# A change to a kernel

A Trainium2 kernel in raw Bass. Each change is traced through the code before it is run; then its result is given, and at the end why.

## The inputs

From the reference program:

~~~python
D_MODEL = 1024
BATCH = 1
SEQ = 256
DEPTH = 1
N_MIXERS = 3
N_LAYERS_A = len(range(0, DEPTH, N_MIXERS))
N_LAYERS_B = len(range(1, DEPTH, N_MIXERS))
N_LAYERS_C = len(range(2, DEPTH, N_MIXERS))
DEEPNORM_ALPHA = (2.0 * DEPTH) ** 0.25
DEEPNORM_BETA = (8.0 * DEPTH) ** -0.25
LN_EPS = 1e-5
A_HEADS = 8
A_HEAD_DIM = D_MODEL // A_HEADS
MOBA_BLOCK = 256
MOBA_TOPK = 3
MOBA_Q_CHUNK = 16
REL_BUCKETS = 32
REL_MAX_DIST = 128
B_GROUPS = 8
B_WIDTH = 2 * D_MODEL
B_CHUNK = 128
C_HEADS = 4
C_KEY_DIM = D_MODEL // 2
C_VAL_DIM = D_MODEL
C_DK = C_KEY_DIM // C_HEADS
C_DV = C_VAL_DIM // C_HEADS
C_GATE_RANK = 16
C_GATE_NORMALIZER = 16.0
C_CHUNK = 64
C_IN_WIDTH = 2 * C_KEY_DIM + 2 * C_VAL_DIM + C_GATE_RANK
N_EXPERTS = 32
TOP_K = 4
D_EXPERT = D_MODEL
SWIGLU_LIMIT = 7.0
SWIGLU_ALPHA = 1.702
MOE_ROW_BLOCK = 128
DEPTH_2 = 2
N_HEADS = 16
HEAD_DIM = D_MODEL // N_HEADS
D_FF = ((8 * D_MODEL // 3 + 127) // 128) * 128
CONV_WIDTH = 3
Q_BLOCK = 128
N_MIXERS_2 = 2
def setup_inputs(seed=0):
    out = dict(first_inputs(seed))
    for name, value in second_inputs(seed + 1).items():
        if name != "x":
            out[name + "_2"] = value
    return out
def setup_inputs(seed=0):
    import zlib
    import numpy as np
    out = dict(_drawn_inputs(seed))
    spreads = {}
    factors = {'moe_b_router': 2.914,
     'moe_b_gate_up': 8.0,
     'moe_b_down': 8.0,
     'g_mix_post_2': 2.725,
     'g_ffn_post_2': 2.899,
     'b_conv_2': 7.984}
    for name, (base, spread) in spreads.items():
        noise = np.random.default_rng([zlib.crc32(name.encode()), seed]).standard_normal(out[name].shape)
        drawn = base * np.exp(spread * noise) if base else spread * noise
        out[name] = __import__('jax').numpy.asarray(drawn.astype(out[name].dtype))
    for name, factor in factors.items():
        out[name] = (out[name] * factor).astype(out[name].dtype)
    return out
~~~

## The kernel

This version passes the check below. Parts that the changes do not touch are left out, as marked.

~~~python
from contextlib import ExitStack
import numpy as np
import concourse.bass as bass
from concourse import mybir
F32 = mybir.dt.float32
BF16 = mybir.dt.bfloat16
I32 = mybir.dt.int32
ALU = mybir.AluOpType
ACT = mybir.ActivationFunctionType
AX_X = mybir.AxisListType.X
P = 128
T = 256
TT = T // P
D = 1024
KD = D // P
HALF = 512
# ... lines 17 to 23 left out
F = 2816
FT = F // P
BUCKETS = 32
MAX_DIST = 128
ALPHA = 2.0 ** 0.25
LN_EPS = 1e-5
RMS_EPS = 1e-6
# ... lines 31 to 33 left out
MODW = 6 * D
MB = 384
NMB = MODW // MB
R_WO, R_ACC, R_STREAM, R_GTG1, R_BMOD = 0, 8192, 14336, 20480, 22528
SLOT = 2048
GU_SLOTS, DN_SLOTS = 8, 4
SLOTS = GU_SLOTS + DN_SLOTS
# ... lines 41 to 47 left out
def block_kernel(nc, a, out):
    with ExitStack() as ctx:
        def sb(name, shape, dt=F32):
            return ctx.enter_context(nc.sbuf_tensor(name, shape, dt))
        def sem(name):
            return ctx.enter_context(nc.semaphore(name))
        ds = bass.ds
        R = sb("big", [P, SLOTS * SLOT])
        G = sb("group_weights", [P, 2, 3 * D])
        XA = sb("x_rows", [P, TT, D])
        YB = sb("y_rows", [P, TT, D])
        XT = sb("x_cols", [P, KD, T])
        OT = sb("att_cols", [P, KD, T])
        SC = sb("scratch", [P, 8192])
        LNC = sb("ln_consts", [P, 2, D])
        GTG0 = sb("gate_gain0", [P, 2, D])
        ident = sb("ident", [P, P])
        ones = sb("ones", [P, P])
# ... lines 66 to 78 stand in the diff
        gsc = sb("scale_cols", [P, 2, 16])
        wfg = sb("w_fg", [P, KD, 16])
        st = sb("stats", [P, 48])
        items_i = sb("items", [1, NIT + 1], I32)
        PS = ctx.enter_context(nc.psum_tensor("ps", [P, 8, HALF], F32))
        wo_r = R[:, R_WO:R_WO + 8 * D].rearrange("p (k n) -> p k n", k=KD)
        macc = R[:, R_ACC:R_ACC + MODW]
        mstream = [R[:, R_STREAM + s * KD * MB:R_STREAM + (s + 1) * KD * MB].rearrange("p (k n) -> p k n", k=KD)
                   for s in range(2)]
        gtg = [GTG0[:, :, :], R[:, R_GTG1:R_GTG1 + 2 * D].rearrange("p (a n) -> p a n", a=2)]
        bmod_rows = R[:, R_BMOD:R_BMOD + 2 * D].rearrange("p (a n) -> p a n", a=2)
# ... lines 90 to 136 left out
        junk = [part(2048 + 1024 * s, 1024) for s in range(2)]
        ssq = st[:, 0:2]
        rstd = st[:, 2:4]
        mhalf = st[:, 4:6]
        nmx = st[:, 6:10]
        psum_l = st[:, 10:14]
        mv = st[:, 14:18].rearrange("p (t v) -> p t v", t=2)
        bst = st[:, 18:42].rearrange("p (t h v) -> p t h v", t=2, h=2)
        tmp2 = st[:, 42:44]
# ... lines 146 to 165 left out
        vec_ready = sem("vec_ready")
        cond_ready = sem("cond_ready")
# ... lines 168 to 174 stand in the diff
        xn_ready = sem("xn_ready")
        ssq_ready = sem("ssq_ready")
        var_ready = sem("var_ready")
        rstd_ready = sem("rstd_ready")
# ... lines 179 to 192 left out
        lnp_ready = sem("lnp_ready")
        sp_ready = sem("sp_ready")
# ... lines 195 to 206 stand in the diff
        y_read = sem("y_read")
        x_updated = sem("x_updated")
# ... lines 209 to 214 left out
        ew = [sem(f"expert_w{s}") for s in range(SLOTS)]
# ... lines 216 to 235 left out
        fgu_done = sem("fgu_done")
        cv_ready = sem("cv_ready")
# ... lines 238 to 243 stand in the diff
        cum_done = sem("cum_done")
        ncum_ready = sem("ncum_ready")
        ncum_written = sem("ncum_written")
        ncum_loaded = sem("ncum_loaded")
        out_stored = sem("out_stored")
        def bank(b, n=HALF, rows=slice(0, P), at=0):
            return PS[rows, b, at:at + n]
        def banks(b, n):
            return PS[:, :, :].rearrange("p b n -> p (b n)")[:, b * HALF:b * HALF + n]
# ... lines 253 to 260 left out
        def _(sp):
            def att_weights(p, g, half, s):
                src = rows_of(w_qkv[p]).rearrange("p k (c n) -> p k c n", c=3)
                for c in range(3):
                    sp.dma_start(G[:, s, c * D:(c + 1) * D].rearrange("p (k n) -> p k n", k=KD),
                                 src[:, :, c, ds(g * P, P)]).then_inc(att_w[s], 16)
            def mod_block(p, m, s):
                sp.dma_start(mstream[s], rows_of(a["w_mod_2"][p])[:, :, ds(m * MB, MB)]).then_inc(mod_w[s], 16)
            def attention_loads(p):
                att_weights(p, 0, 0, 0)
                if p == 2:
                    sp.wait_ge(fgu_done, FT)
                    sp.wait_ge(fdn_done, FT)
                att_weights(p, 1, 0, 1)
                if p == 1:
                    sp.wait_ge(ew_used, n_items * SLOTS)
                if p < 2:
# ... lines 278 to 288 stand in the diff
                        sp.wait_ge(qkv_done, i * 2 + (NG * p + s - 1))
# ... lines 290 to 296 stand in the diff
            def ffn_weights(L, j, s):
                for c, name in enumerate(("w_ffn_gate_2", "w_ffn_up_2")):
                    sp.dma_start(G[:, s, c * D:(c + 1) * D].rearrange("p (k n) -> p k n", k=KD),
                                 rows_of(a[name][L])[:, :, ds(j * P, P)]).then_inc(ffn_w[s], 16)
            def ffn_down(L, j, s):
                sp.dma_start(G[:, s, 2 * D:3 * D], a["w_ffn_down_2"][L][ds(j * P, P), :]).then_inc(ffn_dw[s], 16)
            def ffn_loads(L):
                for s in range(2):
                    sp.wait_ge(qkv_done, NG * (L + 1) + NG - 1 + s)
                    ffn_weights(L, s, s)
                    ffn_down(L, s, s)
                with sp.Fori(1, FT // 2) as i:
                    for s in range(2):
                        sp.wait_ge(fgu_done, i * 2 + (FT * L + s - 1))
                        ffn_weights(L, i * 2 + s, s)
                        sp.wait_ge(fdn_done, i * 2 + (FT * L + s - 1))
                        ffn_down(L, i * 2 + s, s)
            def expert_slot(e, s):
                if s < GU_SLOTS:
                    src = a["moe_w_gate_up"][0, ds(e, 1)].rearrange("a (k p) n -> p (a k) n", p=P)[:, s, :]
                    sp.dma_start(slot[s], src).then_inc(ew[s], 16)
                else:
                    d = s - GU_SLOTS
                    src = a["moe_w_down"][0, ds(e, 1)].rearrange("a (k p) n -> p (a k) n", p=P)[:, 2 * d:2 * d + 2, :]
                    sp.dma_start(slot[s].rearrange("p (k n) -> p k n", k=2), src).then_inc(ew[s], 16)
            sp.dma_start(XA[:, :, :], x_rows).then_inc(x_loaded, 16)
            attention_loads(0)
# ... lines 324 to 333 stand in the diff
            sp.wait_ge(items_ready, 1)
            n_items = sp.value_load(items_i[0:1, NIT:NIT + 1], min_val=E, max_val=E + MAX_EXTRA)
            with sp.Fori(1, n_items) as i:
                e = sp.value_load(items_i[0:1, ds(i, 1)], min_val=0, max_val=E - 1)
                for s in range(SLOTS):
                    sp.wait_ge(ew_used, i * SLOTS + (s + 1 - SLOTS))
                    expert_slot(e, s)
            attention_loads(1)
            ffn_loads(0)
            sp.wait_ge(fgu_done, FT - 1)
# ... lines 344 to 352 stand in the diff
                pool.memset(t[:, :], inside)
                pool.drain()
                pool.affine_select(out=t[:, :], in_=t[:, :], compare_op=op, fill=outside, base=0,
                                   pattern=[[pattern, P]], channel_multiplier=mult)
            triangle(ident, 0.0, 1.0, -1, 1, ALU.not_equal)
            triangle(ltri, 1.0, 0.0, -1, 1, ALU.is_ge)
            triangle(ustr, 1.0, 0.0, 1, -1, ALU.is_gt)
            triangle(uinc, 1.0, 0.0, 1, -1, ALU.is_ge)
            triangle(identb, 0.0, 1.0, -1, 1, ALU.not_equal)
# ... lines 362 to 392 stand in the diff
                    else:
                        pe.wait_ge(xn_ready, TT * (k - 1) + t + 1)
                    for c in range(KD):
                        last = pe.transpose(PS[:, c // 2, (c % 2) * T + t * P:(c % 2) * T + (t + 1) * P],
                                            src[:, t, c * P:(c + 1) * P], ident[:, :])
                        if t == TT - 1 and c % 2:
                            last.then_inc(xt_turned, 1)
            def qkv(p, g, half, s):
                pe.wait_ge(att_w[s], half * 48 + (48 * (NG // 2) * p + 48))
                if not (p == 0 and isinstance(g, int) and g == 0):
                    pe.wait_ge(v_evac, g + NG * p)
                w = G[:, s, :].rearrange("p (c k n) -> p c k n", c=3, k=KD)
                for c, (b, at) in enumerate(((0, 0), (1, 0), (0, T))):
                    dst = bank(b, T, at=at)
                    for k in range(KD):
# ... lines 408 to 455 left out
            def values(p, g, s):
# ... lines 457 to 467 left out
                else:
                    for h in range(2):
                        r = slice(HD2 * h, HD2 * (h + 1))
                        mm(bank(6, T, r), V[:, s, 0, r], PT[:, h * T:(h + 1) * T], start=True, stop=False,
                           skip_group_check=True)
# ... lines 473 to 488 stand in the diff
                        decay_sums(g - 1)
# ... lines 490 to 536 stand in the diff
            def feed_forward(L):
                def gate_up(j, jh, s):
                    pe.wait_ge(ffn_w[s], jh * 32 + (32 * (FT // 2) * L + 32))
                    if not (L == 0 and isinstance(j, int) and j < 2):
                        pe.wait_ge(fact_ready, j + (FT * L - 1))
                    w = G[:, s, 0:2 * D].rearrange("p (c k n) -> p c k n", c=2, k=KD)
                    for c in range(2):
                        for k in range(KD):
                            last = mm(bank(4 + s, T, at=c * T), w[:, c, k, :], XT[:, k, :],
                                      start=(k == 0), stop=(k == KD - 1))
                    last.then_inc(fgu_done, 1)
                def down(j, jh, s, first=False, end=False):
                    pe.wait_ge(ffn_dw[s], jh * 16 + (16 * (FT // 2) * L + 16))
                    pe.wait_ge(fact_ready, j + (FT * L + 1))
                    for t in range(TT):
                        for n in range(2):
# ... lines 553 to 558 stand in the diff
                down(0, 0, 0, first=True)
                with pe.Fori(1, FT // 2) as i:
# ... lines 561 to 564 left out
                down(FT - 1, FT // 2 - 1, 1, end=True)
# ... lines 566 to 664 left out
            def forget_gates():
# ... lines 666 to 675 left out
                mm(bank(7, P, slice(0, 16), at=P), lf[:, 0, :], ones[:, :], start=True, stop=False)
# ... lines 677 to 680 left out
            for L in range(2):
                pe.transpose(bank(4, 64, at=L * 256), vrow[0:64, L, 0:P], ident[0:64, 0:64])
                last = pe.transpose(bank(4, 88, at=L * 256 + 64), vrow[0:88, L, P:2 * P], ident[0:88, 0:88])
            last.then_inc(vec_turned, 1)
            pe.wait_ge(silu_ready, 1)
            pe.transpose(bank(6, 8), vrow[0:8, 0, 2 * P:3 * P], ident[0:8, 0:8]).then_inc(cond_turned, 1)
            turn_rows(0)
# ... lines 688 to 694 stand in the diff
            routing()
            experts()
            for L in range(2):
                turn_rows(2 + 2 * L)
                wait_columns(2 + 2 * L)
# ... lines 700 to 707 stand in the diff
                feed_forward(L)
        @blk.scalar
        def _(act):
            fn = act.activation
# ... lines 712 to 724 left out
            act.dma_start(LNC[:, 0, :], bcast(a["ln_g"][0, 0])).then_inc(lnc_loaded, 16)
            act.dma_start(LNC[:, 1, :], bcast(a["ln_b"][0, 0])).then_inc(lnc_loaded, 16)
            def modulation_rows(p):
                act.dma_start(bmod_rows[:, :, :], bcast(a["b_mod_2"][p].rearrange("(c n) -> c n", n=D)[2:6:3, :]))\
                   .then_inc(modvec_loaded, 16)
                act.dma_start(gtg[p][:, 0, :], bcast(a["g_mix_post_2"][p])).then_inc(modvec_loaded, 16)
                act.dma_start(gtg[p][:, 1, :], bcast(a["g_ffn_post_2"][p])).then_inc(modvec_loaded, 16)
            modulation_rows(0)
            act.wait_ge(vrow_loaded, 16 * 11)
            fn(vrow[0:8, 0, 2 * P:3 * P], vrow[0:8, 0, 2 * P:3 * P], ACT.Silu).then_inc(silu_ready, 1)
            act.wait_ge(bias_row_ready, 1)
            act.dma_start(bias_d, bias_row.unsqueeze(1).to_broadcast([8, P, 384])).then_inc(bias_written, 16)
            act.wait_ge(bias_written, 16)
            act.dma_start(bias_tiles, bass.AP(tensor=bias_d.tensor, offset=P - 1, ap=[[383, P], [P * 384, 8], [1, T]]))\
               .then_inc(bias_loaded, 16)
            def columns(k, scale=None, shift=None):
                for c in (0, 1, 4, 5):
                    act.wait_ge(xt_turned, 4 * k + c // 2 + 1)
                    src = PS[:, c // 2, (c % 2) * T:(c % 2 + 1) * T]
                    if scale is None:
                        last = fn(XT[:, c, :], src, ACT.Copy)
                    else:
                        last = fn(XT[:, c, :], src, ACT.Identity, bias=shift[:, c:c + 1], scale=scale[:, c:c + 1])
                last.then_inc(xt_act, 1)
            def evacuate(p, g):
                act.wait_ge(qkv_done, g + (NG * p + 1))
                if p == 1:
                    for h in range(2):
                        r = slice(HD2 * h, HD2 * (h + 1))
                        fn(qab[r, h, :], PS[r, 0, 0:T], ACT.Copy, scale=HD2 ** -0.5)
                else:
                    fn(qab[:, 0, :], PS[:, 0, 0:T], ACT.Copy, scale=(P if p == 0 else HD2) ** -0.5)
                fn(vT, PS[:, 0, T:2 * T], ACT.Copy).then_inc(qv_evac, 1)
            def softplus_tail(g):
# ... lines 759 to 763 left out
                fn(Ssb, Ssb, ACT.Ln, bias=1.0).then_inc(lnp_ready, 1)
            def weights_from_sums(g):
                act.wait_ge(r_done, g + 1)
                fn(PT, banks(2, 768), ACT.Exp, scale=-1.0).then_inc(at_ready, 1)
            def softmax_exp(p, g):
                act.wait_ge(max_ready, g + (NG * (p // 2) + 1))
                segs = ((0, T), (T, P)) if p == 0 else ((0, T), (T, T), (512, P), (640, P))
                for n, (lo, w) in enumerate(segs):
                    last = fn(Pr[:, lo:lo + w], Ssb[:, lo:lo + w], ACT.Exp, bias=nmx[:, n:n + 1],
                              accum_out=psum_l[:, n:n + 1])
                last.then_inc(exp_ready, 1)
            def turned_probs(p, g):
# ... lines 776 to 784 stand in the diff
                    if p == 1:
# ... lines 786 to 799 stand in the diff
                    step(p, g, False)
                if p == 1:
# ... lines 802 to 811 stand in the diff
            act.dma_start(br, bcast(a["moe_b_router"][0])).then_inc(small_loaded, 16)
            act.wait_ge(rt_dve, 1)
# ... lines 814 to 820 stand in the diff
            n_items = act.value_load(items_i[0:1, NIT:NIT + 1], min_val=E, max_val=E + MAX_EXTRA)
            def gathered(j):
                act.wait_ge(gat_mm, j + 1)
                fn(xe, bank(6), ACT.Copy).then_inc(xe_ev, 1)
            act.wait_ge(zero_ready, 1)
            fn(psum_l[:, 0:1], ident[:, 0:1], ACT.Copy).then_inc(y_ev, 1)
            fn(psum_l[:, 1:2], ident[:, 0:1], ACT.Copy).then_inc(selT_ev, 1)
            gathered(0)
            with act.Fori(0, n_items) as i:
                act.wait_ge(ew_used, i * SLOTS + GU_SLOTS)
                fn(hsb, banks(0, D), ACT.Copy).then_inc(h_ev, 1)
                gathered(i + 1)
                act.wait_ge(g_ready, i + 1)
                fn(ss_b, gs_b, ACT.Sigmoid, scale=SWIGLU_ALPHA).then_inc(sg_ready, 1)
                act.wait_ge(selT_turned, i + 1)
                fn(selT, bank(6, T), ACT.Copy).then_inc(selT_ev, 1)
# ... lines 837 to 844 stand in the diff
                    act.wait_ge(ew_used, n_items * SLOTS)
                    modulation_rows(1)
                if L == 1:
                    act.dma_start(bfg, bcast(a["b_fg_2"][0])).then_inc(small_loaded, 16)
                    act.wait_ge(flog_dve, 1)
                    fn(lfb, lf, ACT.Abs)
                    act.drain()
                    fn(lfb, lfb, ACT.Exp, scale=-1.0)
                    act.drain()
                    fn(lfb, lfb, ACT.Ln, bias=1.0).then_inc(flog_act, 1)
                    act.wait_ge(ncum_ready, 1)
                    act.dma_start(cum_d, ncumR).then_inc(ncum_written, 16)
# ... lines 857 to 873 stand in the diff
            def columns(k, scale=None, shift=None):
                for c in (2, 3, 6, 7):
                    dve.wait_ge(xt_turned, 4 * k + c // 2 + 1)
                    src = PS[:, c // 2, (c % 2) * T:(c % 2 + 1) * T]
                    if scale is None:
                        last = dve.tensor_copy(XT[:, c, :], src)
                    else:
                        last = ts(XT[:, c, :], src, scale[:, c:c + 1], shift[:, c:c + 1], ALU.mult, ALU.add)
# ... lines 882 to 897 left out
            def softplus_sum(g):
                dve.wait_ge(lnp_ready, g + 1)
                stt(Pr, banks(2, 768), 0.0, Ssb, ALU.min, ALU.subtract, reverse1=True).then_inc(sp_ready, 1)
            def softmax(p, g):
                dve.wait_ge(sc_done, g + (NG * p + 1))
                if p == 0:
# ... lines 904 to 907 left out
                    dve.tensor_reduce(nmx[:, 1:2], Ssb[:, T:384], AX_X, ALU.max, negate=True).then_inc(max_ready, 1)
# ... lines 909 to 925 left out
                for k, (lo, w) in enumerate(segs):
                    last = ts(Pr[:, lo:lo + w], Pr[:, lo:lo + w], rcp[:, k:k + 1], None, ALU.mult)
                last.then_inc(prob_ready, 1)
# ... lines 929 to 945 stand in the diff
                with dve.Fori(1, NG // 2) as i:
# ... lines 947 to 1014 stand in the diff
            for b in range(BUCKETS):
                lo, hi = starts[b], starts[b + 1]
                dve.tensor_copy(bias_row[:, T - hi:T - lo], bias_src[:, b:b + 1].to_broadcast([8, hi - lo]))
# ... lines 1018 to 1020 left out
            dve.wait_ge(vec_turned, 1)
# ... lines 1022 to 1036 stand in the diff
            tt(lg, bank(4, 64).rearrange("p (t e) -> p t e", t=2), br.unsqueeze(1).to_broadcast([P, 2, E]), ALU.add)
            dve.drain()
# ... lines 1039 to 1041 left out
            for t in range(TT):
                ts(nmx[:, t:t + 1], m8[:, t, 0:1], -1.0, None, ALU.mult)
# ... lines 1044 to 1057 left out
            dve.memset(tmp_inc, 0.0).then_inc(rt_dve, 1)
# ... lines 1059 to 1080 left out
            dve.memset(tmp_inc, 0.0).then_inc(rt_dve, 1)
# ... lines 1082 to 1096 left out
            dve.memset(tmp_inc, 0.0).then_inc(rt_dve, 1)
# ... lines 1098 to 1117 left out
            dve.memset(tmp_inc, 0.0).then_inc(rt_dve, 1)
# ... lines 1119 to 1130 left out
            def accumulate(i):
                for q, b in enumerate((4, 5, 0, 1)):
# ... lines 1133 to 1135 left out
                    tt(y, y, bank(b), ALU.add).then_inc(acc_done, 1)
            choose(0)
            gathered_columns(0)
            with dve.Fori(0, n_items) as i:
# ... lines 1140 to 1153 left out
                ts(gs_b, gs_b, LIMIT, None, ALU.min).then_inc(g_ready, 1)
                ts(us_b, us_b, LIMIT, -LIMIT, ALU.min, ALU.max)
                dve.drain()
                stt(us_b, us_b, 1.0, gs_b, ALU.add, ALU.mult)
                dve.drain()
                dve.wait_ge(sg_ready, i + 1)
                tt(actT, us_b, ss_b, ALU.mult).then_inc(act_ready, 1)
                accumulate(i)
                gathered_columns(i + 1)
# ... lines 1163 to 1180 stand in the diff
                    dve.memset(kab, 0.0)
                columns(2 + 2 * L, gsc[:, L, 0:8], shc[:, L, 0:8])
                if L == 1:
                    dve.wait_ge(small_loaded, 48)
                    dve.wait_ge(flog_done, 1)
                    tt(lf, bank(4, 32).rearrange("p (t h) -> p t h", t=2),
                       bfg.unsqueeze(1).to_broadcast([P, 2, 16]), ALU.add)
                    dve.drain()
                    dve.memset(tmp_inc, 0.0).then_inc(flog_dve, 1)
                    dve.wait_ge(flog_act, 1)
                    stt(lf, lf, 0.0, lfb, ALU.min, ALU.subtract).then_inc(flog_dve, 1)
                    dve.wait_ge(cum_done, 1)
                    dve.tensor_copy(cumT, bank(5, 32).rearrange("p (t h) -> p t h", t=2))
                    ts(ncumR, bank(7, T, slice(0, 16)), -1.0, None, ALU.mult).then_inc(ncum_ready, 1)
# ... lines 1195 to 1203 stand in the diff
                    gate = bank(4 + s, T)
                    col = lambda r: vcol[:, L, ds(j + (64 + r * FT), 1)]
                    ts(cv[s], gate, col(2), col(3), ALU.mult, ALU.add)
                    dve.drain()
                    stt(cv[s][:, 1:T], gate[:, 0:T - 1], col(1), cv[s][:, 1:T], ALU.mult, ALU.add)
                    dve.drain()
                    stt(cv[s][:, 2:T], gate[:, 0:T - 2], col(0), cv[s][:, 2:T], ALU.mult, ALU.add)\
                        .then_inc(cv_ready, 1)
                    dve.wait_ge(sl_ready, j + (FT * L + 1))
                    if w:
                        dve.wait_ge(fdn_done, j + (FT * L - 1))
                    tt(aT[s], sl[s], bank(4 + s, T, at=T), ALU.mult).then_inc(fact_ready, 1)
                for s in range(2):
                    ffn_tile(s, s, False)
# ... lines 1218 to 1224 stand in the diff
        "w_conv_2", "b_conv_2", "w_ffn_down_2"]
def kernel(**inputs):
# ... lines 1227 to 1238 left out
~~~

## The check

Each version is built for the chip and then run in the instruction-level simulator with its race detector on. The run must end, and the outputs must be finite and agree with the reference within bounds. A version can fail by a data race, a semaphore race, a deadlock, NaN or inf, wrong values, a read of memory that it has not written, or a refusal by the build. The simulator fills memory that was never written with NaN and refuses most reads of bytes that still belong to an earlier tile.

## Change 1, to the kernel above

~~~diff
--- before.py
+++ after.py
@@ -66,13 +66,12 @@
         ltri = sb("ltri", [P, P])
         ustr = sb("ustrict", [P, P])
         uinc = sb("uinc", [P, P])
-        pick4 = sb("pick4", [P, P])
         identb = sb("identb", [P, P], BF16)
         mask0 = sb("mask_strict", [P, P], BF16)
         mask1 = sb("mask_causal", [P, P], BF16)
         iota64 = sb("iota64", [P, CAP])
         iotaj = sb("iotaj", [P, MAX_EXTRA + 1])
-        ccrep = sb("cond_rep", [P, KD, 32])
+        cc = sb("cond_cols", [P, KD])
         vcol = sb("vec_cols", [P, 2, 152])
         modc = sb("mod_cols", [P, 32])
         shc = sb("shift_cols", [P, 2, 16])
@@ -168,7 +167,6 @@
         silu_ready = sem("silu_ready")
         cond_turned = sem("cond_turned")
         lnc_loaded = sem("lnc_loaded")
-        lnc_used = sem("lnc_used")
         xt_turned = sem("xt_turned")
         xt_act = sem("xt_act")
         xt_dve = sem("xt_dve")
@@ -195,12 +193,11 @@
         r_done = sem("r_done")
         at_ready = sem("at_ready")
         mod_w = [sem(f"mod_w{s}") for s in range(2)]
-        mod_mm = sem("mod_mm")
-        mod_ev = sem("mod_ev")
+        mod_summed = sem("mod_summed")
+        modfin_rows = sem("modfin_rows")
+        modfin_gates = sem("modfin_gates")
         modfin_turned = sem("modfin_turned")
-        modfin_red = sem("modfin_red")
-        modfin_rows = sem("modfin_rows")
-        modfin_done = sem("modfin_done")
+        modfin_read = sem("modfin_read")
         modvec_loaded = sem("modvec_loaded")
         wo_loaded = sem("wo_loaded")
         y_done = sem("y_done")
@@ -238,6 +235,7 @@
         sl_ready = sem("sl_ready")
         fact_ready = sem("fact_ready")
         fdn_done = sem("fdn_done")
+        fy_done = sem("fy_done")
         flog_done = sem("flog_done")
         flog_dve = sem("flog_dve")
         flog_act = sem("flog_act")
@@ -278,11 +276,11 @@
                     mod_block(p, 0, 0)
                     mod_block(p, 1, 1)
                     for m in (2, 3):
-                        sp.wait_ge(mod_mm, NMB * p + m - 1)
+                        sp.wait_ge(mod_summed, NMB * p + m - 1)
                         mod_block(p, m, m % 2)
                 if p > 0:
                     if p == 2:
-                        sp.wait_ge(y_done, 2)
+                        sp.wait_ge(y_done, 4)
                     sp.dma_start(wo_r, rows_of(w_out[p])).then_inc(wo_loaded, 16)
                 with sp.Fori(1, NG // 2) as i:
                     for s in range(2):
@@ -290,7 +288,7 @@
                         att_weights(p, i * 2 + s, i, s)
                         if p < 2:
                             for r in range(2):
-                                sp.wait_ge(mod_mm, i * 4 + (NMB * p + 2 * s + r - 1))
+                                sp.wait_ge(mod_summed, i * 4 + (NMB * p + 2 * s + r - 1))
                                 mod_block(p, i * 4 + (2 * s + r), r)
                 if p == 0:
                     sp.dma_start(wo_r, rows_of(w_out[p])).then_inc(wo_loaded, 16)
@@ -324,10 +322,15 @@
             sp.wait_ge(qkv_done, NG)
             sp.dma_start(w_rt, rows_of(a["moe_w_router"][0])).then_inc(rt_w, 16)
             sp.dma_start(b_dn_rows, a["moe_b_down"][0]).then_inc(rt_w, 16)
-            sp.wait_ge(modfin_done, 1)
-            for s in range(4, SLOTS):
+            sp.wait_ge(mod_summed, NMB)
+            for s in range(7, 11):
                 expert_slot(0, s)
-            sp.wait_ge(y_done, 1)
+            sp.wait_ge(modfin_gates, 1)
+            expert_slot(0, 11)
+            sp.wait_ge(modfin_turned, 2)
+            for s in range(4, 7):
+                expert_slot(0, s)
+            sp.wait_ge(y_done, 2)
             sp.dma_start(b_gu_rows, a["moe_b_gate_up"][0]).then_inc(b_gu_loaded, 16)
             for s in range(4):
                 expert_slot(0, s)
@@ -344,9 +347,10 @@
             sp.wait_ge(fdn_done, FT - 1)
             attention_loads(2)
             ffn_loads(1)
-            sp.wait_ge(x_updated, 5)
-            sp.dma_start(out[0].rearrange("(t p) d -> p t d", p=P), XA[:, :, :]).then_inc(out_stored, 16)
-            sp.wait_ge(out_stored, 16)
+            for t in range(TT):
+                sp.wait_ge(x_updated, 4 * TT + t + 1)
+                sp.dma_start(out[0, t * P:(t + 1) * P, :], XA[:, t, :]).then_inc(out_stored, 16)
+            sp.wait_ge(out_stored, 16 * TT)
         @blk.gpsimd
         def _(pool):
             def triangle(t, inside, outside, pattern, mult, op):
@@ -362,31 +366,29 @@
             triangle(mask0, 0.0, -NEG, 1, -1, ALU.is_gt)
             triangle(mask1, 0.0, NEG, -1, 1, ALU.is_ge)
             pool.memset(ones[:, :], 1.0)
-            pool.memset(pick4[:, :], 0.0)
-            pool.drain()
-            for r in range(4):
-                pool.memset(pick4[32 * r:32 * r + 1, :], 1.0)
-                pool.drain()
             pool.memset(mhalf, -0.5)
             pool.iota(iota64[:, :], [[1, CAP]], 0, 0, allow_small_or_imprecise_dtypes=True)
             pool.iota(iotaj[:, :], [[1, MAX_EXTRA + 1]], 0, 0, allow_small_or_imprecise_dtypes=True)
             pool.drain()
             pool.memset(tmp2, 0.0).then_inc(consts_ready, 1)
-            def to_rstd(source, scale, eps):
-                pool.tensor_scalar(tmp2, source, scale, eps, ALU.mult, ALU.add)
+            def to_rstd(t, source, scale, eps):
+                pool.tensor_scalar(tmp2[:, t:t + 1], source, scale, eps, ALU.mult, ALU.add)
                 pool.drain()
-                pool.tensor_tensor(rstd, tmp2, mhalf, ALU.pow).then_inc(rstd_ready, 1)
+                pool.tensor_tensor(rstd[:, t:t + 1], tmp2[:, t:t + 1], mhalf[:, t:t + 1], ALU.pow)\
+                    .then_inc(rstd_ready, 1)
             for k in range(2):
-                pool.wait_ge(var_ready, k + 1)
-                to_rstd(mv[:, :, 1], 1.0, LN_EPS)
+                for t in range(TT):
+                    pool.wait_ge(var_ready, TT * k + t + 1)
+                    to_rstd(t, mv[:, t, 1:2], 1.0, LN_EPS)
             for k in range(8):
-                pool.wait_ge(ssq_ready, k + 1)
-                to_rstd(ssq, 1.0 / D, RMS_EPS)
+                for t in range(TT):
+                    pool.wait_ge(ssq_ready, TT * k + t + 1)
+                    to_rstd(t, ssq[:, t:t + 1], 1.0 / D, RMS_EPS)
         @blk.tensor
         def _(pe):
             mm = pe.matmul
             def turn_rows(k):
-                src = XA if k == 0 else YB
+                src = XA if k < 2 else YB
                 for t in range(TT):
                     if k == 0:
                         pe.wait_ge(x_loaded, 16)
@@ -473,16 +475,7 @@
                         last = mm(bank(6, P, r, at=P), V[:, s, 1, r], PT[:, 512 + h * P:512 + (h + 1) * P],
                                   start=False, stop=True, skip_group_check=True)
                 last.then_inc(pv_done, 1)
-            def modulation(p, m, mh, s):
-                pe.wait_ge(mod_w[s], mh * 16 + (16 * (NMB // 2) * p + 16))
-                if m is not None:
-                    pe.wait_ge(mod_ev, m + (NMB * p - 1))
-                for k in range(KD):
-                    r = 32 * (k % 4)
-                    last = mm(PS[r:r + 32, 5 + 2 * s, 0:MB], ccrep[:, k, :], mstream[s][:, k, :],
-                              start=(k < 4), stop=(k >= 4))
-                last.then_inc(mod_mm, 1)
-            def step(p, g, half, s, first, head):
+            def step(p, g, half, s, first):
                 qkv(p, g, half, s)
                 if not first:
                     if p == 1:
@@ -490,47 +483,49 @@
                     else:
                         turn_probs(p, g - 1)
                 turn_v(p, g, s)
-                if p < 2:
-                    modulation(p, None if (p == 0 and first) else g * 2, g, 0)
                 if p == 1 and not first:
                     values(p, g - 1, 1 - s)
                 scores(p, g)
                 if p != 1 and not first:
                     values(p, g - 1, 1 - s)
-                if p < 2:
-                    modulation(p, None if (p == 0 and first) else g * 2 + 1, g, 1)
             def attention(p):
-                step(p, 0, 0, 0, True, True)
-                step(p, 1, 0, 1, False, True)
+                step(p, 0, 0, 0, True)
+                step(p, 1, 0, 1, False)
                 with pe.Fori(1, NG // 2) as i:
                     for s in range(2):
-                        step(p, i * 2 + s, i, s, False, False)
+                        step(p, i * 2 + s, i, s, False)
                 if p == 1:
                     decay_sums(NG - 1)
                 else:
                     turn_probs(p, NG - 1)
                 values(p, NG - 1, 1)
                 pe.wait_ge(o_evac, NG * (p + 1))
-            def finish_modulation(p):
-                pe.wait_ge(mod_ev, NMB * (p + 1))
-                pe.wait_ge(modvec_loaded, 48 * (p + 1))
-                chunks = list(range(16)) + list(range(24, 40))
-                for n, c in enumerate(chunks):
-                    last = pe.transpose(bank(n // 4, P, at=(n % 4) * P), macc[:, c * P:(c + 1) * P], ident[:, :])
+            def modulation_gates(p):
+                pe.wait_ge(mod_summed, NMB * (p + 1))
+                for n, c in enumerate((4, 5, 10, 11)):
+                    last = mm(bank(4 + n), ones[:, :], macc[:, c * HALF:(c + 1) * HALF], start=True, stop=True)
+                last.then_inc(modfin_rows, 1)
+            def modulation_columns(p, r):
+                if r == 0:
+                    pe.wait_ge(modfin_gates, p + 1)
+                else:
+                    pe.wait_ge(modfin_read, TT * p + 1)
+                for n in range(16):
+                    last = pe.transpose(bank(4 + n // 4, P, at=(n % 4) * P),
+                                        macc[:, (24 * r + n) * P:(24 * r + n + 1) * P], ident[:, :])
                 last.then_inc(modfin_turned, 1)
-                pe.wait_ge(modfin_red, p + 1)
-                for n, c in enumerate((4, 5, 10, 11)):
-                    last = mm(bank(n), pick4[:, :], macc[:, c * HALF:(c + 1) * HALF], start=True, stop=True)
-                last.then_inc(modfin_rows, 1)
-                pe.wait_ge(modfin_done, p + 1)
             def project_out(p):
+                if p < 2:
+                    modulation_gates(p)
                 pe.wait_ge(wo_loaded, 16 * (p + 1))
                 for t in range(TT):
                     for k in range(KD):
+                        if t == 1 and p < 2 and k % 4 == 0:
+                            modulation_columns(p, k // 4)
                         for n in range(2):
                             last = mm(bank(2 * t + n), OT[:, k, t * P:(t + 1) * P], wo_r[:, k, n * HALF:(n + 1) * HALF],
                                       start=(k == 0), stop=(k == KD - 1))
-                last.then_inc(y_done, 1)
+                    last.then_inc(y_done, 1)
             def wait_columns(k):
                 pe.wait_ge(xt_act, k + 1)
                 pe.wait_ge(xt_dve, k + 1)
@@ -553,6 +548,8 @@
                             last = mm(bank(2 * t + n), aT[s][:, t * P:(t + 1) * P],
                                       G[:, s, 2 * D + n * HALF:2 * D + (n + 1) * HALF],
                                       start=first, stop=end, skip_group_check=True)
+                        if end and t == 0:
+                            last.then_inc(fy_done, 1)
                     last.then_inc(fdn_done, 1)
                 gate_up(0, 0, 0)
                 gate_up(1, 0, 1)
@@ -688,7 +685,6 @@
             wait_columns(0)
             pe.wait_ge(cond_ready, 1)
             attention(0)
-            finish_modulation(0)
             project_out(0)
             turn_rows(1)
             wait_columns(1)
@@ -700,8 +696,6 @@
                 if L == 1:
                     forget_gates()
                 attention(1 + L)
-                if L == 0:
-                    finish_modulation(1)
                 project_out(1 + L)
                 turn_rows(3 + 2 * L)
                 wait_columns(3 + 2 * L)
@@ -776,9 +770,6 @@
                 act.wait_ge(pt_turned, g + (NG * (p // 2) + 1))
                 w = 384 if p == 0 else 768
                 fn(PT[:, 0:w], banks(4, w), ACT.Copy).then_inc(pt_evac, 1)
-            def mod_part(p, m, s):
-                act.wait_ge(mod_mm, m + (NMB * p + 1))
-                fn(macc[:, ds(m * MB, MB)], bank(5 + 2 * s, MB), ACT.Copy).then_inc(mod_ev, 1)
             def step(p, g, first):
                 evacuate(p, g)
                 if not first:
@@ -786,14 +777,10 @@
                         weights_from_sums(g - 1)
                     else:
                         turned_probs(p, g - 1)
-                if p < 2:
-                    mod_part(p, g * 2, 0)
                 if p == 1:
                     softplus_tail(g)
                 else:
                     softmax_exp(p, g)
-                if p < 2:
-                    mod_part(p, g * 2 + 1, 1)
             def attention(p):
                 step(p, 0, True)
                 with act.Fori(1, NG) as g:
@@ -802,10 +789,14 @@
                     weights_from_sums(NG - 1)
                 else:
                     turned_probs(p, NG - 1)
-            def squares(src, k):
-                for t in range(TT):
-                    last = fn(junk[t], src(t), ACT.Square, accum_out=ssq[:, t:t + 1])
-                last.then_inc(ssq_ready, 1)
+            def squares(src, *ready):
+                for t in range(TT):
+                    act.wait_ge(*ready[t])
+                    fn(junk[t], src(t), ACT.Square, accum_out=ssq[:, t:t + 1]).then_inc(ssq_ready, 1)
+            def product(t):
+                return banks(2 * t, D)
+            def x_row(t):
+                return XA[:, t, :]
             columns(0)
             attention(0)
             columns(1)
@@ -814,7 +805,7 @@
             for t in range(TT):
                 last = fn(ex[:, t, :], lg[:, t, :], ACT.Exp, bias=nmx[:, t:t + 1])
             last.then_inc(rt_act, 1)
-            act.wait_ge(lnc_used, 1)
+            act.wait_ge(xn_ready, TT)
             act.dma_start(LNC[:, 0, :], bcast(a["ln_g"][0, 1])).then_inc(lnc_loaded, 16)
             act.dma_start(LNC[:, 1, :], bcast(a["ln_b"][0, 1])).then_inc(lnc_loaded, 16)
             act.wait_ge(items_ready, 1)
@@ -837,8 +828,7 @@
                 act.wait_ge(ew_used, i * SLOTS + SLOTS)
                 fn(ysb, banks(4, D), ACT.Copy).then_inc(y_ev, 1)
             for L in range(2):
-                act.wait_ge(x_updated, 2 * L + 1)
-                squares(lambda t: XA[:, t, :], 4 * L)
+                squares(x_row, (x_updated, 4 * L + 1), (x_updated, 4 * L + 2))
                 columns(2 + 2 * L, gsc[:, L, 0:8], shc[:, L, 0:8])
                 if L == 0:
                     act.wait_ge(xt_dve, 3)
@@ -857,17 +847,14 @@
                     act.wait_ge(ncum_written, 16)
                     act.dma_start(ncum_b, bcast(cum_d)).then_inc(ncum_loaded, 16)
                 attention(1 + L)
-                act.wait_ge(y_done, L + 2)
-                squares(lambda t: PS[:, 2 * t:2 * t + 2, :].rearrange("p b n -> p (b n)"), 4 * L + 1)
-                act.wait_ge(x_updated, 2 * L + 2)
-                squares(lambda t: XA[:, t, :], 4 * L + 2)
+                squares(product, (y_done, 2 * L + 3), (y_done, 2 * L + 4))
+                squares(x_row, (x_updated, 4 * L + 3), (x_updated, 4 * L + 4))
                 columns(3 + 2 * L, gsc[:, L, 8:16], shc[:, L, 8:16])
                 with act.Fori(0, FT // 2) as i:
                     for s in range(2):
                         act.wait_ge(cv_ready, i * 2 + (FT * L + s + 1))
                         fn(sl[s], cv[s], ACT.Silu).then_inc(sl_ready, 1)
-                act.wait_ge(fdn_done, FT * (L + 1))
-                squares(lambda t: PS[:, 2 * t:2 * t + 2, :].rearrange("p b n -> p (b n)"), 4 * L + 3)
+                squares(product, (fy_done, L + 1), (fdn_done, FT * (L + 1)))
         @blk.vector
         def _(dve):
             tt, ts, stt = dve.tensor_tensor, dve.tensor_scalar, dve.scalar_tensor_tensor
@@ -929,17 +916,32 @@
             def heads_out(p, g):
                 dve.wait_ge(pv_done, g + (NG * p + 1))
                 dve.tensor_copy(OT[:, ds(g, 1), :].squeeze(1), bank(6, T)).then_inc(o_evac, 1)
+            def modulation(p, g, r):
+                dve.wait_ge(mod_w[r], g * 16 + (16 * (NMB // 2) * p + 16))
+                w, acc = mstream[r], bank(5 + 2 * r, MB)
+                ts(acc, w[:, 0, :], cc[:, 0:1], None, ALU.mult)
+                dve.drain()
+                for k in range(1, KD - 1):
+                    stt(acc, w[:, k, :], cc[:, k:k + 1], acc, ALU.mult, ALU.add)
+                    dve.drain()
+                stt(macc[:, ds(g * (2 * MB) + r * MB, MB)], w[:, KD - 1, :], cc[:, KD - 1:KD], acc,
+                    ALU.mult, ALU.add).then_inc(mod_summed, 1)
             def step(p, g, s, first):
                 evacuate(p, g)
                 value_rows(p, g, s)
                 if p == 1 and not first:
                     heads_out(p, g - 1)
                 if p == 1:
+                    modulation(p, g, 0)
                     softplus_sum(g)
                 else:
                     softmax(p, g)
                 if p != 1 and not first:
                     heads_out(p, g - 1)
+                if p == 0:
+                    modulation(p, g, 0)
+                if p < 2:
+                    modulation(p, g, 1)
             def attention(p):
                 step(p, 0, 0, True)
                 step(p, 1, 1, False)
@@ -947,68 +949,52 @@
                     for s in range(2):
                         step(p, i * 2 + s, s, False)
                 heads_out(p, NG - 1)
-            def finish_modulation(p):
-                dve.wait_ge(modfin_turned, p + 1)
-                for b in range(8):
-                    dve.tensor_reduce(modc[:, 4 * b:4 * b + 4],
-                                      bank(b).rearrange("p (c q r) -> p c q r", c=4, q=4)[:, :, :, 0], AX_X, ALU.add)
-                dve.drain()
-                dve.memset(tmp_inc, 0.0).then_inc(modfin_red, 1)
+            def modulation_gates(p):
+                dve.wait_ge(modvec_loaded, 48 * (p + 1))
+                dve.wait_ge(modfin_rows, p + 1)
                 for k in range(2):
-                    tt(shc[:, p, 8 * k:8 * k + 8], modc[:, 16 * k:16 * k + 8], vcol[:, p, 24 * k:24 * k + 8], ALU.add)
-                    tt(modc[:, 16 * k + 8:16 * k + 16], modc[:, 16 * k + 8:16 * k + 16],
-                       vcol[:, p, 24 * k + 8:24 * k + 16], ALU.add)
+                    tt(banks(4 + 2 * k, D), banks(4 + 2 * k, D), bmod_rows[:, k, :], ALU.add)
                 dve.drain()
                 for k in range(2):
-                    stt(gsc[:, p, 8 * k:8 * k + 8], modc[:, 16 * k + 8:16 * k + 16], 1.0,
-                        vcol[:, p, 48 + 8 * k:56 + 8 * k], ALU.add, ALU.mult)
-                dve.wait_ge(modfin_rows, p + 1)
-                for k in range(2):
-                    tt(bmod_rows[:, k, :], banks(2 * k, D), bmod_rows[:, k, :], ALU.add)
+                    last = tt(gtg[p][:, k, :], banks(4 + 2 * k, D), gtg[p][:, k, :], ALU.mult)
+                last.then_inc(modfin_gates, 1)
+            def modulation_columns(p, r):
+                dve.wait_ge(modfin_turned, TT * p + r + 1)
+                for b in range(4):
+                    last = dve.tensor_reduce(modc[:, 4 * b:4 * b + 4], bank(4 + b).rearrange("p (c q) -> p c q", c=4),
+                                             AX_X, ALU.add)
+                last.then_inc(modfin_read, 1)
                 dve.drain()
-                for k in range(2):
-                    last = tt(gtg[p][:, k, :], gtg[p][:, k, :], bmod_rows[:, k, :], ALU.mult)
-                last.then_inc(modfin_done, 1)
-            def layer_norm_stats(source, k):
-                for t in range(TT):
-                    stt(YB[:, t, :], XA[:, t, :], ALPHA, source(t), ALU.mult, ALU.add)
+                tt(shc[:, p, 8 * r:8 * r + 8], modc[:, 0:8], vcol[:, p, 24 * r:24 * r + 8], ALU.add)
+                tt(modc[:, 8:16], modc[:, 8:16], vcol[:, p, 24 * r + 8:24 * r + 16], ALU.add)
                 dve.drain()
-                for t in range(TT):
-                    for h in range(2):
-                        dve.bn_stats(bst[:, t, h, :], YB[:, t, h * HALF:(h + 1) * HALF])
+                stt(gsc[:, p, 8 * r:8 * r + 8], modc[:, 8:16], 1.0, vcol[:, p, 48 + 8 * r:56 + 8 * r],
+                    ALU.add, ALU.mult)
+            def layer_norm_stats(t, source):
+                y = banks(2 * t, D)
+                stt(y, XA[:, t, :], ALPHA, source, ALU.mult, ALU.add)
                 dve.drain()
-                for t in range(TT):
-                    last = dve.bn_aggr(mv[:, t, :], bst[:, t, :, :])
-                last.then_inc(var_ready, 1)
-            def layer_norm_apply(k):
-                dve.wait_ge(rstd_ready, k + 1)
-                for t in range(TT):
-                    ts(YB[:, t, :], YB[:, t, :], mv[:, t, 0:1], rstd[:, t:t + 1], ALU.subtract, ALU.mult)
+                for h in range(2):
+                    dve.bn_stats(bst[:, t, h, :], y[:, h * HALF:(h + 1) * HALF])
                 dve.drain()
+                dve.bn_aggr(mv[:, t, :], bst[:, t, :, :]).then_inc(var_ready, 1)
+            def layer_norm_apply(k, t):
+                y = banks(2 * t, D)
                 dve.wait_ge(lnc_loaded, 32 * (k + 1))
-                for t in range(TT):
-                    tt(YB[:, t, :], YB[:, t, :], LNC[:, 0, :], ALU.mult)
                 dve.drain()
-                for t in range(TT):
-                    last = tt(YB[:, t, :], YB[:, t, :], LNC[:, 1, :], ALU.add)
-                    if k == 0:
-                        last.then_inc(xn_ready, 1)
+                stt(y, y, mv[:, t, 0:1], LNC[:, 0, :], ALU.subtract, ALU.mult)
                 dve.drain()
-                for t in range(TT):
-                    last = dve.tensor_copy(XA[:, t, :], YB[:, t, :])
-                return last
-            def normed_rows(n):
-                dve.wait_ge(rstd_ready, n + 1)
-                for t in range(TT):
-                    ts(YB[:, t, :], XA[:, t, :], rstd[:, t:t + 1], None, ALU.mult).then_inc(xn_ready, 1)
-            def add_normed(n, g):
-                dve.wait_ge(rstd_ready, n + 1)
-                for t in range(TT):
-                    stt(YB[:, t, :], banks(2 * t, D), rstd[:, t:t + 1], g, ALU.mult, ALU.mult)
+                dve.wait_ge(rstd_ready, TT * k + t + 1)
+                return stt(XA[:, t, :], y, rstd[:, t:t + 1], LNC[:, 1, :], ALU.mult, ALU.add)
+            def normed_rows(n, t):
+                dve.wait_ge(rstd_ready, TT * n + t + 1)
+                ts(YB[:, t, :], XA[:, t, :], rstd[:, t:t + 1], None, ALU.mult).then_inc(xn_ready, 1)
+            def add_normed(n, t, g):
+                y = banks(2 * t, D)
+                dve.wait_ge(rstd_ready, TT * n + t + 1)
+                stt(y, y, rstd[:, t:t + 1], g, ALU.mult, ALU.mult)
                 dve.drain()
-                for t in range(TT):
-                    last = tt(XA[:, t, :], XA[:, t, :], YB[:, t, :], ALU.add)
-                last.then_inc(x_updated, 1)
+                tt(XA[:, t, :], XA[:, t, :], y, ALU.add).then_inc(x_updated, 1)
             tmp_inc = rcp[:, 3:4]
             dve.wait_ge(rel_loaded, 16)
             starts = bucket_starts()
@@ -1022,15 +1008,17 @@
             for L in range(2):
                 dve.tensor_copy(vcol[:, L, :], bank(4, 152, at=L * 256))
             dve.wait_ge(cond_turned, 1)
-            dve.tensor_copy(ccrep[:, :, :], bank(6, 8).unsqueeze(2).to_broadcast([P, KD, 32])).then_inc(cond_ready, 1)
+            dve.tensor_copy(cc[:, :], bank(6, KD)).then_inc(cond_ready, 1)
             dve.wait_ge(bias_row_ready, 1)
             columns(0)
             dve.wait_ge(bias_loaded, 16)
             attention(0)
-            finish_modulation(0)
-            dve.wait_ge(y_done, 1)
-            layer_norm_stats(lambda t: banks(2 * t, D), 0)
-            layer_norm_apply(0).then_inc(lnc_used, 1)
+            modulation_gates(0)
+            for t in range(TT):
+                modulation_columns(0, t)
+                dve.wait_ge(y_done, t + 1)
+                layer_norm_stats(t, banks(2 * t, D))
+                layer_norm_apply(0, t).then_inc(xn_ready, 1)
             columns(1)
             dve.wait_ge(rt_pe, 1)
             dve.wait_ge(small_loaded, 32)
@@ -1163,18 +1151,11 @@
             accumulate(n_items)
             dve.drain()
             for t in range(TT):
-                stt(YB[:, t, :], XA[:, t, :], ALPHA, YB[:, t, :], ALU.mult, ALU.add)
-            dve.drain()
-            for t in range(TT):
-                for h in range(2):
-                    dve.bn_stats(bst[:, t, h, :], YB[:, t, h * HALF:(h + 1) * HALF])
-            dve.drain()
-            for t in range(TT):
-                last = dve.bn_aggr(mv[:, t, :], bst[:, t, :, :])
-            last.then_inc(var_ready, 1)
-            layer_norm_apply(1).then_inc(x_updated, 1)
+                layer_norm_stats(t, YB[:, t, :])
+                layer_norm_apply(1, t).then_inc(x_updated, 1)
             for L in range(2):
-                normed_rows(2 + 4 * L)
+                for t in range(TT):
+                    normed_rows(2 + 4 * L, t)
                 if L == 0:
                     dve.memset(qab, 0.0)
                 else:
@@ -1195,9 +1176,14 @@
                     dve.wait_ge(ncum_loaded, 16)
                 attention(1 + L)
                 if L == 0:
-                    finish_modulation(1)
-                add_normed(3 + 4 * L, gtg[L][:, 0, :])
-                normed_rows(4 + 4 * L)
+                    modulation_gates(1)
+                for t in range(TT):
+                    if L == 0:
+                        modulation_columns(1, t)
+                    if t == 1:
+                        normed_rows(4 + 4 * L, 0)
+                    add_normed(3 + 4 * L, t, gtg[L][:, 0, :])
+                normed_rows(4 + 4 * L, 1)
                 columns(3 + 2 * L, gsc[:, L, 8:16], shc[:, L, 8:16])
                 def ffn_tile(j, s, w):
                     dve.wait_ge(fgu_done, j + (FT * L + 1))
@@ -1218,7 +1204,8 @@
                 with dve.Fori(1, FT // 2) as i:
                     for s in range(2):
                         ffn_tile(i * 2 + s, s, True)
-                add_normed(5 + 4 * L, gtg[L][:, 1, :])
+                for t in range(TT):
+                    add_normed(5 + 4 * L, t, gtg[L][:, 1, :])
 _INS = ["x", "rel_bias", "a_w_in", "a_w_out", "ln_g", "ln_b", "moe_w_router", "moe_b_router", "moe_w_gate_up",
         "moe_b_gate_up", "moe_w_down", "moe_b_down", "c_2", "w_mod_2", "b_mod_2", "g_mix_pre_2", "g_mix_post_2",
         "w_qkv_2", "w_o_2", "w_fg_2", "b_fg_2", "g_ffn_pre_2", "g_ffn_post_2", "w_ffn_gate_2", "w_ffn_up_2",
~~~

### Trace

1. The hunks, in order.
- Buffers: `pick4` goes; `ccrep` becomes `cc` [P, KD].
- Semaphores: `lnc_used`, `mod_mm`, `mod_ev`, `modfin_red`, `modfin_done` go; `mod_summed`, `modfin_gates`, `modfin_read`, `fy_done` come.
- SP: `mstream` refills follow `mod_summed`; `y_done` targets double; the first expert's slots load in four groups; the output is stored per tile.
- Pool: `to_rstd` runs per tile on column `t`.
- PE `turn_rows`: source is `XA` for k<2; banks 0 to 3.
- PE: `modulation` and `finish_modulation` go; `modulation_gates` and `modulation_columns` use banks 4 to 7 inside `project_out`; `y_done` is per tile; `fy_done` is added.
- ACT: `mod_part` goes; `squares` is per tile; the `LNC` reload follows `xn_ready`.
- DVE: new `modulation` on banks 5 and 7; layer norm and `add_normed` work in place in `banks(2 * t, D)`, per tile; call order changes.

2. Modulation stream. NMB = 6144/384 = 16, two blocks per group, so eight groups. DVE handles block 2g+r in `mstream[r]` behind `mod_w[r] >= g*16 + 128p + 16`: 16 at g=0, 128 at g=7, 144 at p=1, g=0. SP loads block m behind `mod_summed >= 16p + m - 1`: block 2 at 1, block 4 (i=1, s=0, r=0) at 3, block 15 (i=3, s=1, r=1) at 14. Count m-1 is the last read of block m-2, the previous holder of the slot. Does it cycle? Weights for g=4 are issued after SP passes `mod_summed >= 6`, which comes at the end of DVE step 2, and that step needs only groups 0 to 2, already loaded. No cycle.

3. `acc` in banks 5 and 7. Each `stt` has one PSUM tensor input, `acc`; `w` and `cc` are SBUF, within the limit of one PSUM tensor input that the Trainium skill, "PSUM — Partial Sum Buffer", sets for VectorE. Outputs are fp32. `ts` writes `acc` first and drains separate the chain. `turned_probs` covers `banks(4, 384)`, bank 4 alone, at p=0; 768 columns only at p=2, where no modulation runs. The bodies of `scores` and `turn_v` are left out. `cc` is written with `cond_ready`; PE passes `cond_ready` before `attention(0)`, and the DVE `modulation` sits behind `softmax`, which needs `sc_done`. Ordered.

4. PE `modulation_gates`. It writes banks 4 to 7 behind `mod_summed >= 16` and `o_evac >= 8`, so DVE has left banks 5, 7 and 6. `ones` sums the per-partition partials of `macc`; chunks 4, 5, 10, 11 are columns 2048 to 3071 and 5120 to 6143, matching `[2:6:3]` of the bias. The removed `modvec_loaded` wait reappears on DVE, the reader.

5. `modulation_columns`. PE r=0 follows `modfin_gates >= p+1`; r=1 follows `modfin_read >= 2p+1`. DVE waits `modfin_turned >= 2p+r+1`: 1, 2, 3, 4. DVE increments `modfin_read` before it needs `y_done >= 1`, and PE gave `y_done` 1 before t=1 began, so both advance. The transposes go to banks 4 to 7 while the open groups are in banks 2 and 3; no written-bits are shared. Chunks 0 to 15 and 24 to 39 match the old list.

6. Expert slots in `R`, 2048 columns each; the definition of `slot` is left out. By offset, `mstream` 14336 to 20479 is slots 7 to 9, free at `mod_summed` 16; slot 10 is `R_GTG1`, not used for p=0; slot 11 is `bmod_rows`, read before `modfin_gates` 1; `macc` is slots 4 to 6, last read at `modfin_turned` 2; `wo_r` is slots 0 to 3, last read at `y_done` 2. Each wait matches its reader.

7. Counters. Pool gives `rstd_ready` 1 to 4 for the layer norms and 5 to 20 after. `layer_norm_apply(k, t)` waits 2k+t+1; `normed_rows(2, 0)` waits 5; the last `add_normed(9, 1)` waits 20. `x_updated` gets 2 from the second layer norm and 4 per layer, 10 in all; SP waits 9 and 10. `xn_ready` is 1, 2 from the first layer norm, then two per `normed_rows` pair, as `TT * (k - 1) + t + 1` expects. All targets are reachable.

8. `turn_rows(1)` against the first layer norm. DVE runs, for t = 0 then 1: `modulation_columns(0, t)`, `wait_ge(y_done, t + 1)`, `layer_norm_stats(t, banks(2 * t, D))`, `layer_norm_apply(0, t).then_inc(xn_ready, 1)`. So `xn_ready` reaches 1 before DVE touches tile 1, whose projection lies in banks 2 and 3. PE, after `project_out(0)`, enters `turn_rows(1)` at t=0 with a single wait, `pe.wait_ge(xn_ready, TT * (k - 1) + t + 1)`, which is 1. The loop `for c in range(KD)` then writes `PS[:, c // 2, (c % 2) * T + t * P : ...]`: c=4 is bank 2 columns 0 to 127, c=5 bank 2 columns 256 to 383, c=6 and c=7 the same columns of bank 3.

Does anything hold c=4 to 7 until DVE is finished with banks 2 and 3? The hunk ends at `pe.wait_ge(x_loaded, 16)` and the printed code goes on with `else:`, so the function is complete and has no second wait. `project_out(0)` and `turn_rows(1)` are adjacent calls. DVE for t=1 waits on `modfin_turned >= 2` and `y_done >= 2`, both given before these transposes, then runs `stt(y, XA[:, t, :], ALPHA, source, ...)`, `bn_stats` and two more `stt` on banks 2 and 3, signalling only at `xn_ready` 2. In the old code both tiles were moved to `YB` and drained before the first `xn_ready`; that guard went with the block. The PE writes and the DVE reads and writes cover the same bytes with no semaphore between them. The same skill page states that a TensorE write and a VectorE access on one bank and quadrant collide, without arbitration. This is a data race, and it also overwrites tile 1's projection.

9. The same pattern later. At t=1, `normed_rows(4 + 4 * L, 0)` increments `xn_ready` to 5 (L=0) ahead of `add_normed(3 + 4 * L, 1, ...)`, which works in banks 2 and 3. `turn_rows(3)` at t=0 needs 5 and writes those banks. ACT's read of `product(1)` came before its square of `XA[:, 0]`, so ACT is clear, but DVE is not. A second race, later in the run. `turn_rows(2)` differs: DVE finishes both tiles of the second layer norm before `normed_rows(2, 0)` signals 3.

10. Remaining places. `act.wait_ge(xn_ready, TT)` follows the last `LNC` read, so the reload is safe. `fy_done` sits on the last matmul into banks 0 and 1, and "TensorE: Matmul & The Clock Gate" in the Trainium skill states that matmuls end in program order; ACT then reads banks 0 and 1 while PE writes 2 and 3. `mv` is read after `dve.drain()` in `layer_norm_apply`. SBUF shrinks and the semaphore count falls by one, so no space sum is needed.

11. Weighing. The printed lines show no illegal operand and no unreachable wait before the end of the first attention. The first fault met is step 8: the transposes of `turn_rows(1)` into banks 2 and 3 are unordered with the in-place layer norm of tile 1 on every schedule. Step 9 repeats it later, and wrong values would follow only if the run continued. The forecast is a data race on PSUM banks 2 and 3.

Verdict before the run: it fails with a data race (chance of passing: 4 in 100).

### Result

The version failed with a data race.

~~~text
PsumBankConflict: PSUM bank conflict (core 0): DVE READ(ps) and the earlier PE WRITE(ps) both use PSUM bank 2, partitions 0-31, and nothing orders them: the earlier instruction is PE instruction #359 and engine DVE is only synchronized with PE instructions through #353.
Prior Instruction I-982 :  PE Matmult out=[dt.float32@ps_set+1280:[[4096, 128], [1, 128]]] in=[dt.float32@ident_set:[[128, 128], [1, 128]], dt.float32@x_rows_set+640:[[2048, 128], [1, 128]]] start_tensor_calc=True stop_tensor_calc=True is_transpose=True tile_size=(128, 128) tile_position=(0, 0) 
Current Instruction I-2756 : DVE TensorScalarPtr wait:S[y_done]>=2 out=[dt.float32@ps_set+1024:[[4096, 128], [1, 1024]]] in=[dt.float32@x_rows_set+1024:[[2048, 128], [1, 1024]], 1.189207115002721, dt.float32@ps_set+1024:[[4096, 128], [1, 1024]]] op0=AluOpType.mult reverse0=False op1=AluOpType.add reverse1=False apply_transpose=False is_tensor_scalar_addr=False is_scalar_tensor_tensor=True is_tensor_tensor_scan=False negate_second_output=False 
~~~

## Trying a fix

Step 8 found this fault: the transposes of `turn_rows(1)` for tile 0 write bank 2 while DVE's I-2756, waiting only on `y_done` 2, uses it; DVE is synchronized with PE through #353, not #359. Step 9 repeats it. A wait before c=4 must supply the second `xn_ready`.

~~~diff
--- before.py
+++ after.py
@@ -396,4 +396,6 @@
                         pe.wait_ge(xn_ready, TT * (k - 1) + t + 1)
                     for c in range(KD):
+                        if k % 2 and t == 0 and c == KD // 2:
+                            pe.wait_ge(xn_ready, TT * k)
                         last = pe.transpose(PS[:, c // 2, (c % 2) * T + t * P:(c % 2) * T + (t + 1) * P],
                                             src[:, t, c * P:(c + 1) * P], ident[:, :])
~~~

For k = 1, 3 and 5 the targets 2, 6 and 10 come after DVE's last use of banks 2 and 3, and DVE needs none of the held transposes, so no cycle arises. Banks 0 and 1 are already released by the first signal. The remaining risk is a fault in the later parts that the stopped run never reached, above all where the second layer norm takes over banks 2 and 3 after the left-out expert code. Chance of passing: 79 in 100.

The patched version passed the check.

The run confirms that the wait orders the transposes; the patched version was not run on a chip. It cures the fault for `turn_rows(1)`, 3 and 5, though no run tested the later calls alone. It gives up the overlap of tile 0's last four transposes with tile 1's work. Moving those transposes to other banks could keep it only where those banks are free: before `turn_rows(1)`, `modulation_columns(0, 1)` still uses banks 4 to 7 after `xn_ready` 1, so a wait for its reads would be needed.

## Why change 1 failed

The rule is in the message and in the Trainium skill, "PSUM — Partial Sum Buffer": two engines on one bank and quadrant need a semaphore between them. The old kernel had the same transpose line. It was protected because DVE moved both tiles into `YB` and drained before the first `xn_ready`.

A chip would be harmed too (not run): that page gives a collision error and wrong data, and transposes that land first overwrite part of the projection.

The trace in hindsight. One clause of step 8 is false as worded: `xn_ready` 2 is not DVE's only signal for tile 1, since `bn_aggr` also increments `var_ready`. The printed waits on `var_ready` are on Pool, so PE is not held and the conclusion stands. Step 8 decided the case with the right cause. The second race of step 9 was not reached in the failing run; the patched version closes it with the same wait. Step 3 rested on the left-out `scores` and `turn_v`, and step 6 on the left-out `slot`. The patched version keeps those lines, which settles the operand and bank doubts for the build and the checker, not for the chip.

To carry over. When a change keeps work in place in PSUM and turns a whole-batch signal into a per-tile one, list every bank that the released engine writes after the first tile's signal. Check each against the banks that later tiles still occupy.
